# A change to a kernel

A Trainium2 kernel in Tile for eight cores. Each change is traced through the code before it is run; then its result is given, and at the end why.

## The inputs

From the reference program:

~~~python
D_MODEL = 1024
BATCH = 1
SEQ = 256
DEPTH = 1
MLSTM_HEADS = 4
MLSTM_HEAD_DIM = 256
MLSTM_WIDTH = MLSTM_HEADS * MLSTM_HEAD_DIM
MLSTM_CONV = 4
MLSTM_CHUNK = 64
MOBA_HEADS = 8
MOBA_HEAD_DIM = 128
MOBA_WIDTH = MOBA_HEADS * MOBA_HEAD_DIM
MOBA_BLOCK = 256
MOBA_TOPK = 3
MOBA_Q_CHUNK = 32
NUM_BUCKETS = 32
REL_MAX_DISTANCE = 128
D_FF = 2816
FFN_CONV = 3
ALPHA = (2 * DEPTH) ** 0.25
BETA = (8 * DEPTH) ** -0.25
LN_EPS = 1e-5
SPLIT_SIZES = (MLSTM_WIDTH, MLSTM_WIDTH, MLSTM_WIDTH, MLSTM_WIDTH,
               MLSTM_HEADS, MLSTM_HEADS,
               MOBA_WIDTH, MOBA_WIDTH, MOBA_WIDTH,
               D_MODEL, D_MODEL)
N_IN = 4 * MLSTM_WIDTH + 2 * MLSTM_HEADS + 3 * MOBA_WIDTH + 2 * D_MODEL
MLSTM_V_START = 2 * MLSTM_WIDTH
MLSTM_F_START = 4 * MLSTM_WIDTH + MLSTM_HEADS
MOBA_V_START = 4 * MLSTM_WIDTH + 2 * MLSTM_HEADS + 2 * MOBA_WIDTH
kernel_name = "hybrid_mlstm_moba_convffn_deepnorm"
~~~

The reference program's inputs, by name, type and shape, before any split over the cores:

~~~text
x: bfloat16 [1, 256, 1024]
w_in: bfloat16 [1, 1024, 9224]
b_in: bfloat16 [1, 9224]
conv_qk: bfloat16 [1, 4, 2048]
mlstm_norm: bfloat16 [1, 1024]
rel_bias: bfloat16 [32, 8]
w_branch_a: bfloat16 [1, 1024, 1024]
w_branch_b: bfloat16 [1, 1024, 1024]
w_out: bfloat16 [1, 1024, 1024]
ln1_g: bfloat16 [1, 1024]
ln1_b: bfloat16 [1, 1024]
w_up: bfloat16 [1, 1024, 5632]
conv_ffn: bfloat16 [1, 3, 5632]
w_down: bfloat16 [1, 2816, 1024]
ln2_g: bfloat16 [1, 1024]
ln2_b: bfloat16 [1, 1024]
~~~

## The kernel

This version passes the check below.

~~~python
import math
import ml_dtypes
import numpy as np
import concourse.bass as bass
import concourse.tile as tile
from concourse import mybir
BF = mybir.dt.bfloat16
F32 = mybir.dt.float32
ALU = mybir.AluOpType
ACTF = mybir.ActivationFunctionType
AX = mybir.AxisListType
ET = mybir.EngineType
GROUPS = [list(range(8))]
ALPHA = 2.0 ** 0.25
EPS = 1e-5
NEG = -1.0e30
OFF_Q, OFF_K, OFF_V, OFF_O, OFF_IF = 0, 1024, 2048, 3072, 4096
OFF_QB, OFF_KB, OFF_VB, OFF_GA, OFF_GB = 4104, 5128, 6152, 7176, 8200
FT = [(0, 128), (128, 128), (256, 96)]
def input_shard_spec():
    all8 = ("core_a", "core_b", "hbm")
    return {
        "mlstm_norm": (None, ("core_a", "core_b")),
        "rel_bias": (None, all8),
        "w_branch_a": (None, None, all8),
        "w_branch_b": (None, None, all8),
        "w_out": (None, None, all8),
        "w_down": (None, all8, None),
    }
def _onehot():
    n = np.arange(256, dtype=np.float32)
    nf = np.maximum(n, 16).astype(np.float32)
    large = 16 + (np.log(nf / np.float32(16)) / np.float32(math.log(8.0)) * np.float32(16)).astype(np.int32)
    large = np.minimum(large, 31)
    bucket = np.where(n < 16, n.astype(np.int32), large)
    t = np.zeros((33, 384), dtype=np.float32)
    for j in range(384):
        if j <= 255:
            t[bucket[255 - j], j] = 1.0
        else:
            t[32, j] = NEG
    return t.astype(ml_dtypes.bfloat16)
def kernel(tc: tile.TileContext, ins: dict, outs: list) -> None:
    nc = tc.nc
    V, S, G, PE, SP = nc.vector, nc.scalar, nc.gpsimd, nc.tensor, nc.sync
    x = ins["x"].rearrange("b s d -> (b s) d")
    w_in = ins["w_in"].rearrange("b d n -> (b d) n")
    b_in = ins["b_in"]
    out = outs[0].rearrange("b s d -> (b s) d")
    onehot_d = nc.inline_tensor(_onehot(), name="t5_onehot")
    with (
        tc.sbuf_pool(name="sb", bufs=1) as sb,
        tc.psum_pool(name="ps", bufs=7) as pp,
        tc.psum_pool(name="pd_", bufs=1) as dp,
        tc.manual_schedule(engines={ET.PE, ET.SP, ET.Activation, ET.DVE}),
    ):
        def st(shape, dt, name):
            return sb.tile(shape, dt, name=name)
        def bank(dt=F32):
            return pp.tile([128, 512 if dt == F32 else 1024], dt, name="bank", tag="bank")
        S.preload_act_table_set("natural_log_exp_and_others")
        x_sb = st([128, 2, 1024], BF, "x_sb")
        for t in range(2):
            SP.dma_start(out=x_sb[:, t, :], in_=x[t * 128:(t + 1) * 128, :])
        w3 = w_in.rearrange("(k p) n -> p k n", p=128)
        w_if = st([128, 8, 8], BF, "w_if")
        SP.dma_start(out=w_if[:], in_=w3[:, :, OFF_IF:OFF_IF + 8])
        bif = st([128, 8], BF, "bif")
        S.dma_start(out=bif[:], in_=b_in[:, OFF_IF:OFF_IF + 8].partition_broadcast(128))
        pid_a = S.partition_id()
        pid_s = SP.partition_id()
        head_a, head_s = pid_a // 2, pid_s // 2
        cqo = st([8, 256], BF, "cqo")
        S.dma_start(out=cqo[:], in_=ins["conv_qk"].rearrange("b t (a c) -> (b t a) c", c=1024)[:, bass.ds(head_a * 256, 256)])
        brow1 = st([1, 4, 256], BF, "brow1")
        S.dma_start(out=brow1[:], in_=b_in[:, 0:4096].rearrange("b (a c) -> b a c", c=1024)[:, :, bass.ds(head_a * 256, 256)])
        brow2 = st([1, 5, 128], BF, "brow2")
        S.dma_start(out=brow2[:], in_=b_in[:, 4104:9224].rearrange("b (a c) -> b a c", c=1024)[:, :, bass.ds(pid_a * 128, 128)])
        def wload(name, off, n):
            t = st([128, 8, n], BF, name)
            SP.dma_start(out=t[:], in_=w3[:, :, bass.ds(off, n)])
            return t
        def after(dma, prev):
            tc.add_manual_dep(dma.ins, prev.ins.name, mybir.DependencyInfo(mybir.DependencyClass.Sync, mybir.DependencyReason.DATA), reason="load behind exchange")
        wk = wload("wk", head_s * 256 + OFF_K, 256)
        wq = wload("wq", head_s * 256 + OFF_Q, 256)
        wkb = wload("wkb", pid_s * 128 + OFF_KB, 128)
        wqb = wload("wqb", pid_s * 128 + OFF_QB, 128)
        wo = wload("wo", head_s * 256 + OFF_O, 256)
        wv = wload("wv", head_s * 256 + OFF_V, 256)
        wz = st([128, 512], BF, "wz")
        V.memset(wz[:], 0.0)
        dum = dp.tile([128, 512], F32, name="dum")
        def warm(n, cols=256):
            for _ in range(n):
                PE.matmul(dum[:, 0:cols], lhsT=wz[:, 0:128], rhs=wz[:, 0:cols], start=True, stop=True)
        ident = st([128, 128], BF, "ident")
        G.memset(ident[:], 1.0)
        G.affine_select(ident[:], ident[:], [[-1, 128]], ALU.is_equal, 0.0, base=0, channel_multiplier=1)
        rb33 = st([33, 1], BF, "rb33")
        V.memset(rb33[:], 1.0)
        G.dma_start(out=rb33[0:32, :], in_=ins["rel_bias"][:, :])
        onehot = st([33, 384], BF, "onehot")
        G.dma_start(out=onehot[:], in_=onehot_d[:, :])
        ones_b = st([128, 128], BF, "ones_b")
        V.memset(ones_b[:], 1.0)
        half_b = st([1, 1], BF, "half_b")
        V.memset(half_b[:], 0.5)
        ones_f = st([128, 128], F32, "ones_f")
        V.memset(ones_f[:], 1.0)
        zeros = st([128, 256], BF, "zeros")
        V.memset(zeros[:], 0.0)
        neghalf = st([128, 2], F32, "neghalf")
        V.memset(neghalf[:], -0.5)
        epst = st([1, 1], F32, "epst")
        V.memset(epst[:], EPS)
        xT = st([128, 8, 259], BF, "xT")
        V.memset(xT[:, :, 0:3], 0.0)
        onesp = st([1, 259], BF, "onesp")
        V.memset(onesp[:], 1.0)
        V.memset(onesp[:, 0:3], 0.0)
        kpre = st([128, 2, 259], BF, "kpre")
        V.memset(kpre[:, :, 0:3], 0.0)
        vm = st([128, 2, 257], BF, "vm")
        V.memset(vm[:, :, 256:257], 1.0)
        ub = st([128, 2, 3, 258], BF, "ub")
        V.memset(ub[:, :, :, 0:2], 0.0)
        pid_v = V.partition_id()
        head_v, half_v = pid_v // 2, pid_v % 2
        oneso = st([1, 131], BF, "oneso")
        V.tensor_copy(oneso[:], onesp[:, bass.ds(half_v * 128, 131)])
        ident_f = st([128, 128], F32, "ident_f")
        V.tensor_copy(ident_f[:], ident[:])
        warm(7, 512)
        pid_g = G.partition_id()
        tri_f = st([128, 128], F32, "tri_f")
        G.affine_select(tri_f[:], ones_f[:], [[1, 128]], ALU.is_ge, 0.0, base=0, channel_multiplier=-1)
        maskt = st([128, 384], BF, "maskt")
        G.affine_select(maskt[:], wz[:, 0:384], [[1, 384]], ALU.is_ge, NEG, base=-128, channel_multiplier=-1)
        cf_r = st([3, 2, 352], BF, "cf_r")
        G.dma_start(out=cf_r[:], in_=ins["conv_ffn"].rearrange("b t (a f) -> (b t) a f", a=2)[:, :, bass.ds(pid_g * 352, 352)])
        ln1_r = st([16, 128], BF, "ln1_r")
        G.dma_start(out=ln1_r[0:8, :], in_=ins["ln1_g"].rearrange("b (n p) -> (b n) p", p=128))
        G.dma_start(out=ln1_r[8:16, :], in_=ins["ln1_b"].rearrange("b (n p) -> (b n) p", p=128))
        anti = st([128, 128], BF, "anti")
        G.affine_select(anti[:], ones_b[:], [[1, 128]], ALU.is_equal, 0.0, base=-127, channel_multiplier=1)
        gain = st([128, 256], BF, "gain")
        G.dma_start(out=gain[:], in_=ins["mlstm_norm"][:, :].partition_broadcast(128))
        g4 = st([128, 128], F32, "g4")
        G.memset(g4[:], 0.25)
        g4v = g4[:].rearrange("p (a b) -> p a b", b=4)
        G.affine_select(g4v, g4v, [[-4, 32], [0, 4]], ALU.is_ge, 0.0, base=0, channel_multiplier=1)
        G.affine_select(g4v, g4v, [[4, 32], [0, 4]], ALU.is_ge, 0.0, base=3, channel_multiplier=-1)
        for t in range(2):
            for kk in range(2):
                p = bank(BF)
                for k in range(4):
                    PE.transpose(p[:, k * 128:(k + 1) * 128], x_sb[:, t, (kk * 4 + k) * 128:(kk * 4 + k + 1) * 128], ident[:])
                eng = V.tensor_copy if kk == 0 else S.copy
                eng(xT[:, kk * 4:kk * 4 + 4, 3 + t * 128:3 + (t + 1) * 128], p[:, 0:512].rearrange("p (k t) -> p k t", k=4))
        msk = st([128, 2, 128], F32, "msk")
        V.tensor_copy(msk[:].rearrange("p i t -> p (i t)"), maskt[:, bass.ds(half_v * 128, 256)])
        tb = bank(BF)
        for ct in range(2):
            PE.transpose(tb[:, ct * 8:ct * 8 + 8], cqo[:, ct * 128:(ct + 1) * 128], ident[0:8, 0:8])
        taps = st([128, 2, 4, 2], F32, "taps")
        V.tensor_copy(taps[:].rearrange("p c t a -> p (c t a)"), tb[:, 0:16])
        own = st([128, 7], F32, "own")
        bo = bank()
        for c in range(2):
            PE.matmul(bo[:, c:c + 1], lhsT=brow1[:, 1, c * 128:(c + 1) * 128], rhs=ones_b[0:1, 0:1], start=True, stop=True)
        V.tensor_copy(own[:, 0:2], bo[:, 0:2])
        warm(5)
        dg = st([128, 2, 2, 4, 128], BF, "dg")
        def dgb(a, ct, eng):
            for j in range(4):
                if eng is V:
                    V.tensor_scalar(dg[:, a, ct, j], ident[:], taps[:, ct, j, a:a + 1], None, ALU.mult)
                else:
                    S.activation(dg[:, a, ct, j], ident[:], ACTF.Copy, scale=taps[:, ct, j, a:a + 1])
        dgb(1, 0, V)
        dgb(0, 0, S)
        fp = bank()
        for i in range(2):
            for k in range(8):
                PE.matmul(fp[:, i * 8:(i + 1) * 8], lhsT=xT[:, k, 3 + i * 128:3 + (i + 1) * 128], rhs=w_if[:, k, :], start=(k == 0), stop=(k == 7))
        warm(2)
        fi = st([128, 2, 8], F32, "fi")
        for i in range(2):
            V.tensor_tensor(fi[:, i], fp[:, i * 8:(i + 1) * 8], bif[:], ALU.add)
        fo = st([128, 2, 2], F32, "fo")
        V.tensor_copy(fo[:, :, 1:2], fi[:, :, bass.ds(head_v + 4, 1)])
        ab = st([128, 2], F32, "ab")
        V.scalar_tensor_tensor(ab[:], fo[:, :, 1], -1.0, fo[:, :, 1], ALU.mult, ALU.max)
        S.activation(ab[:], ab[:], ACTF.Exp, scale=-1.0)
        S.activation(ab[:], ab[:], ACTF.Ln, bias=1.0)
        tc.keep_in_program_order(S.preload_act_table_set("exp_and_others"))
        V.tensor_copy(fo[:, :, 0:1], fi[:, :, bass.ds(head_v, 1)])
        xo = st([128, 8, 131], BF, "xo")
        V.tensor_copy(xo[:], xT[:, :, bass.ds(half_v * 128, 131)])
        lf = st([128, 2], F32, "lf")
        V.scalar_tensor_tensor(lf[:], fo[:, :, 1], 0.0, ab[:], ALU.min, ALU.subtract)
        kT = st([128, 2, 256], BF, "kT")
        qpre = st([128, 2, 131], BF, "qpre")
        qT = st([128, 2, 128], BF, "qT")
        tk = st([128, 2, 256], F32, "tk")
        tq = st([128, 2, 128], F32, "tq")
        cvp = {}
        def kproj(ct):
            p = bank()
            for k in range(8):
                PE.matmul(p[:, 0:256], lhsT=wk[:, k, ct * 128:(ct + 1) * 128], rhs=xT[:, k, 3:259], start=(k == 0), stop=(k == 7))
            return p
        def kconv(ct):
            p2 = bank()
            for j in range(4):
                PE.matmul(p2[:, 0:256], lhsT=dg[:, 1, ct, j], rhs=kpre[:, ct, j:j + 256], start=(j == 0), stop=(j == 3))
            S.activation(tk[:, ct], p2[:, 0:256], ACTF.Tanh, scale=0.5)
            cvp[1, ct] = p2
        def kfin(ct):
            V.scalar_tensor_tensor(kT[:, ct], tk[:, ct], 1.0, cvp[1, ct][:, 0:256], ALU.add, ALU.mult)
        def qproj(ct):
            p = bank()
            for k in range(8):
                PE.matmul(p[:, 0:131], lhsT=wq[:, k, ct * 128:(ct + 1) * 128], rhs=xo[:, k, :], start=(k == 0), stop=False)
            PE.matmul(p[:, 0:131], lhsT=brow1[:, 0, ct * 128:(ct + 1) * 128], rhs=oneso[:], start=False, stop=True)
            S.copy(qpre[:, ct], p[:, 0:131])
        def qconv(ct):
            p2 = bank()
            for j in range(4):
                PE.matmul(p2[:, 0:128], lhsT=dg[:, 0, ct, j], rhs=qpre[:, ct, j:j + 128], start=(j == 0), stop=(j == 3))
            S.activation(tq[:, ct], p2[:, 0:128], ACTF.Tanh, scale=0.5)
            cvp[0, ct] = p2
        def qfin(ct):
            V.scalar_tensor_tensor(qT[:, ct], tq[:, ct], 1.0, cvp[0, ct][:, 0:128], ALU.add, ALU.mult)
        p = kproj(0)
        V.tensor_scalar(kpre[:, 0, 3:259], p[:, 0:256], own[:, 0:1], None, ALU.add)
        p = kproj(1)
        S.activation(kpre[:, 1, 3:259], p[:, 0:256], ACTF.Identity, bias=own[:, 1:2])
        bo2 = bank()
        for c, row in enumerate((brow2[:, 1, :], brow2[:, 0, :], brow2[:, 3, :], brow2[:, 4, :])):
            PE.matmul(bo2[:, c:c + 1], lhsT=row, rhs=half_b[:] if c > 1 else ones_b[0:1, 0:1], start=True, stop=True)
        bp = bank()
        PE.matmul(bp[:, 0:1], lhsT=tri_f[:], rhs=lf[:, 0:1], start=True, stop=True)
        PE.matmul(bp[:, 1:2], lhsT=tri_f[:], rhs=lf[:, 1:2], start=True, stop=False)
        PE.matmul(bp[:, 1:2], lhsT=ones_f[:], rhs=lf[:, 0:1], start=False, stop=True)
        dgb(1, 1, V)
        bcol = st([128, 2], F32, "bcol")
        V.tensor_copy(bcol[:], bp[:, 0:2])
        acol = st([128, 2], F32, "acol")
        V.tensor_tensor(acol[:], fo[:, :, 0], bcol[:], ALU.subtract)
        adg = st([128, 2, 128], F32, "adg")
        for i in range(2):
            V.tensor_scalar(adg[:, i], ident_f[:], acol[:, i:i + 1], None, ALU.mult)
        V.tensor_copy(own[:, 2:6], bo2[:, 0:4])
        nbo = st([128, 1], F32, "nbo")
        V.tensor_scalar(nbo[:], bcol[:, bass.ds(half_v, 1)], -1.0, None, ALU.mult)
        qproj(0)
        kconv(0)
        rp = bank()
        PE.matmul(rp[0:1, 0:384], lhsT=rb33[:], rhs=onehot[:], start=True, stop=True)
        rr = st([1, 384], BF, "rr")
        arow = bank()
        for i in range(2):
            PE.matmul(arow[:, i * 128:(i + 1) * 128], lhsT=ones_f[:], rhs=adg[:, i], start=True, stop=True)
        kfin(0)
        mrow = st([128, 256], F32, "mrow")
        V.tensor_tensor_scan(mrow[:], arow[:, 0:256], zeros[:], 0.0, ALU.max, ALU.max)
        qproj(1)
        kconv(1)
        qconv(0)
        dgb(0, 1, V)
        mo = st([128, 128], F32, "mo")
        V.tensor_copy(mo[:], mrow[:, bass.ds(half_v * 128, 128)])
        kfin(1)
        V.tensor_copy(rr[:], rp[0:1, 0:384])
        hank = st([128, 256], BF, "hank")
        rap = rr[:]
        SP.dma_start(out=hank[:], in_=bass.AP(tensor=rap.tensor, offset=rap.offset, ap=[list(rap.ap[0]), [1, 128], [1, 256]]))
        wvb = wload("wvb", pid_s * 128 + OFF_VB, 128)
        w_a = st([128, 4, 2, 128], BF, "w_a")
        SP.dma_start(out=w_a[:], in_=ins["w_branch_a"].rearrange("b (h p j) d -> p (b h) j d", p=128, j=2))
        w_b = st([128, 8, 128], BF, "w_b")
        SP.dma_start(out=w_b[:], in_=ins["w_branch_b"].rearrange("b (k p) d -> p (b k) d", p=128))
        wgb = wload("wgb", pid_s * 128 + OFF_GB, 128)
        wga = wload("wga", pid_s * 128 + OFF_GA, 128)
        qfin(0)
        for i in range(2):
            V.tensor_tensor(msk[:, 1 - i], msk[:, 1 - i], mo[:], ALU.subtract)
        kb = st([128, 256], BF, "kb")
        qb = st([128, 256], BF, "qb")
        p = bank()
        for k in range(8):
            PE.matmul(p[:, 0:256], lhsT=wkb[:, k, :], rhs=xT[:, k, 3:259], start=(k == 0), stop=(k == 7))
        qconv(1)
        S.activation(kb[:], p[:, 0:256], ACTF.Identity, bias=own[:, 2:3])
        mp = bank()
        PE.matmul(mp[:, 0:1], lhsT=mo[0:1, :], rhs=ones_f[0:1, 0:1], start=True, stop=True)
        dfl = st([128, 1], F32, "dfl")
        dd = st([128, 2, 128], F32, "dd")
        for i in range(2):
            S.activation(dd[:, i], msk[:, 1 - i], ACTF.Exp, bias=acol[:, i:i + 1])
        S.activation(dfl[:], mp[:, 0:1], ACTF.Exp, bias=nbo[:], scale=-1.0)
        qfin(1)
        p = bank()
        for k in range(8):
            PE.matmul(p[:, 0:256], lhsT=wqb[:, k, :], rhs=xT[:, k, 3:259], start=(k == 0), stop=(k == 7))
        V.tensor_scalar(qb[:], p[:, 0:256], own[:, 3:4], 128.0 ** -0.5, ALU.add, ALU.mult)
        tc2 = bank(BF)
        PE.transpose(tc2[:, 0:16], ln1_r[:], ident[0:16, 0:16])
        for a in range(2):
            for i, (f0, fn) in enumerate(FT):
                c0 = 16 + (a * 3 + i) * 4
                PE.transpose(tc2[0:fn, c0:c0 + 3], cf_r[:, a, f0:f0 + fn], ident[0:3, 0:3])
        pT = st([128, 2, 128], BF, "pT")
        for i in range(2):
            p = bank()
            for ct in range(2):
                PE.matmul(p[:, 0:128], lhsT=kT[:, ct, i * 128:(i + 1) * 128], rhs=qT[:, ct], start=(ct == 0), stop=(ct == 1))
            V.scalar_tensor_tensor(pT[:, i], p[:, 0:128], 1.0 / 64.0, dd[:, i], ALU.mult, ALU.mult)
        cfc = st([128, 24], F32, "cfc")
        for a in range(2):
            for i, (f0, fn) in enumerate(FT):
                c0 = (a * 3 + i) * 4
                S.copy(cfc[0:fn, c0:c0 + 3], tc2[0:fn, 16 + c0:16 + c0 + 3])
        gbc = st([128, 8, 2], BF, "gbc")
        S.copy(gbc[:, :, 0], tc2[:, 0:8])
        S.copy(gbc[:, :, 1], tc2[:, 8:16])
        po = bank()
        for k in range(8):
            PE.matmul(po[:, 0:256], lhsT=xo[:, k, 3:131], rhs=wo[:, k, :], start=(k == 0), stop=False)
        PE.matmul(po[:, 0:256], lhsT=ones_b[0:1, :], rhs=brow1[:, 3, :], start=False, stop=True)
        og = st([128, 256], F32, "og")
        S.activation(og[:], po[:, 0:256], ACTF.Tanh, scale=0.5)
        pr = st([128, 384], BF, "pr")
        pe_ = st([128, 384], F32, "pe_")
        sm = st([128, 2, 3], F32, "sm")
        pt = st([128, 384], BF, "pt")
        def msoft(i):
            n = 128 * (i + 1)
            o0 = 128 * i
            sc = bank()
            PE.matmul(sc[:, 0:n], lhsT=qb[:, i * 128:(i + 1) * 128], rhs=kb[:, 0:n], start=True, stop=False)
            PE.matmul(sc[:, 0:n], lhsT=anti[:], rhs=hank[:, 256 - n:256], start=False, stop=True)
            V.reduce_max(sm[:, i, 0:1], sc[:, 0:n], AX.X)
            V.tensor_scalar(sm[:, i, 0:1], sm[:, i, 0:1], -1.0, None, ALU.mult)
            S.activation(pe_[:, o0:o0 + n], sc[:, 0:n], ACTF.Exp, bias=sm[:, i, 0:1], accum_out=sm[:, i, 1:2])
        def msoft2(i):
            n = 128 * (i + 1)
            o0 = 128 * i
            V.reciprocal(sm[:, i, 2:3], sm[:, i, 1:2])
            V.tensor_scalar(pr[:, o0:o0 + n], pe_[:, o0:o0 + n], sm[:, i, 2:3], None, ALU.mult)
        msoft(0)
        msoft(1)
        V.scalar_tensor_tensor(og[:], og[:], 1.0, gain[:], ALU.add, ALU.mult)
        msoft2(0)
        msoft2(1)
        for i in range(2):
            p = bank()
            for k in range(8):
                PE.matmul(p[:, 0:256], lhsT=xT[:, k, 3 + i * 128:3 + (i + 1) * 128], rhs=wv[:, k, :], start=(k == 0), stop=False)
            PE.matmul(p[:, 0:256], lhsT=ones_b[0:1, :], rhs=brow1[:, 2, :], start=False, stop=True)
            S.copy(vm[:, i, 0:256], p[:, 0:256])
        tp = bank(BF)
        for j in range(3):
            PE.transpose(tp[:, j * 128:(j + 1) * 128], pr[:, j * 128:(j + 1) * 128], ident[:])
        V.tensor_copy(pt[:], tp[:, 0:384])
        pn = bank()
        for i in range(2):
            PE.matmul(pn[:, 0:257], lhsT=pT[:, i], rhs=vm[:, i, :], start=(i == 0), stop=(i == 1))
        dn = st([128, 4], F32, "dn")
        bst = st([128, 6], F32, "bst")
        V.bn_stats(bst[:], pn[:, 0:256])
        V.tensor_scalar(dn[:, 0:1], pn[:, 256:257], -1.0, dfl[:], ALU.mult, ALU.max)
        mv = st([128, 2], F32, "mv")
        V.bn_aggr(mv[:], bst[:])
        V.tensor_tensor(dn[:, 0:1], dn[:, 0:1], pn[:, 256:257], ALU.max)
        V.tensor_tensor(dn[:, 1:2], dn[:, 0:1], dn[:, 0:1], ALU.mult)
        V.scalar_tensor_tensor(dn[:, 2:3], dn[:, 1:2], EPS, mv[:, 1:2], ALU.mult, ALU.add)
        G.tensor_tensor(dn[:, 3:4], dn[:, 2:3], neghalf[:, 0:1], ALU.pow)
        yc = st([128, 256], F32, "yc")
        V.scalar_tensor_tensor(yc[:], pn[:, 0:256], mv[:, 0:1], og[:], ALU.subtract, ALU.mult)
        vb = st([128, 2, 128], BF, "vb")
        for i in range(2):
            p = bank()
            for k in range(8):
                PE.matmul(p[:, 0:128], lhsT=xT[:, k, 3 + i * 128:3 + (i + 1) * 128], rhs=wvb[:, k, :], start=(k == 0), stop=False)
            PE.matmul(p[:, 0:128], lhsT=ones_b[0:1, :], rhs=brow2[:, 2, :], start=False, stop=True)
            S.copy(vb[:, i], p[:, 0:128])
        yb = bank()
        PE.matmul(yb[:, 0:128], lhsT=vb[:, 0], rhs=pt[:, 0:128], start=True, stop=True)
        PE.matmul(yb[:, 128:256], lhsT=vb[:, 0], rhs=pt[:, 128:256], start=True, stop=False)
        PE.matmul(yb[:, 128:256], lhsT=vb[:, 1], rhs=pt[:, 256:384], start=False, stop=True)
        ysb = st([128, 256], BF, "ysb")
        ysb_i = S.copy(ysb[:], yb[:, 0:256])
        ya = st([128, 256], BF, "ya")
        V.tensor_scalar(ya[:], yc[:], dn[:, 3:4], 0.5, ALU.mult, ALU.mult)
        yt = bank(BF)
        yav = ya[:].rearrange("t (p j) -> t j p", j=2)
        for j in range(2):
            PE.transpose(yt[:, j * 128:(j + 1) * 128], yav[:, j, :], ident[:])
        ysa = st([128, 256], BF, "ysa")
        ysa_i = V.tensor_copy(ysa[:], yt[:, 0:256])
        V.tensor_copy(own[:, 6:7], gbc[:, bass.ds(pid_v, 1), 0])
        xa = st([128, 256], F32, "xa")
        V.tensor_scalar(xa[:], xT[:, bass.ds(pid_v, 1), 3:259].rearrange("p a t -> p (a t)"), ALPHA, None, ALU.mult)
        w_up = st([128, 8, 2, 352], BF, "w_up")
        wu3 = ins["w_up"].rearrange("b (k p) f -> p (b k) f", p=128)
        w_dn = st([128, 3, 1024], BF, "w_dn")
        wd2 = ins["w_down"].rearrange("b f d -> (b f) d")
        w_o = st([128, 8, 128], BF, "w_o")
        after(SP.dma_start(out=w_o[:], in_=ins["w_out"].rearrange("b (k p) d -> p (b k) d", p=128)), ysa_i)
        SP.dma_start(out=w_up[:, :, 0, :], in_=wu3[:, :, bass.ds(pid_s * 352, 352)])
        dgf = st([128, 2, 3, 3, 128], BF, "dgf")
        def dgf_build(i, a, eng):
            f0, fn = FT[i]
            for j in range(3):
                c0 = (a * 3 + i) * 4 + j
                if eng is S:
                    S.activation(dgf[0:fn, a, i, j], ident[0:fn, :], ACTF.Copy, scale=cfc[0:fn, c0:c0 + 1])
                else:
                    V.tensor_scalar(dgf[0:fn, a, i, j], ident[0:fn, :], cfc[0:fn, c0:c0 + 1], None, ALU.mult)
        ra_ = st([128, 8, 256], BF, "ra_")
        rb_ = st([128, 8, 256], BF, "rb_")
        rm = st([128, 8, 256], BF, "rm")
        rz = st([128, 8, 256], BF, "rz")
        rs = st([128, 8, 4], F32, "rs")
        r4 = st([128, 8, 256], BF, "r4")
        r5 = st([128, 2048], BF, "r5")
        with tc.collective(
            replica_groups=GROUPS,
            shared_outs=[ra_[:], rb_[:], rm[:], rz[:], rs[:], r4[:], r5[:]],
            sems=7,
        ) as cc:
            s1, s2, s3, s4, s5, s6, s7 = cc.sems
            def gather(dst, src, sem, pat="R p f -> S p R f", **kw):
                inc = cc.remote_dma_broadcast_einops(dst, src, remote_sem=sem, repeat=pat, **kw)
                cc.wait_inc(sem, inc, acquire=[dst])
            gather(rb_[:], ysb[:], s2)
            gather(ra_[:], ysa[:], s1)
            tg = st([128, 2, 256], F32, "tg")
            for a, w in ((0, wga), (1, wgb)):
                p = bank()
                for k in range(8):
                    PE.matmul(p[:, 0:256], lhsT=w[:, k, :], rhs=xT[:, k, 3:259], start=(k == 0), stop=(k == 7))
                S.activation(tg[:, a], p[:, 0:256], ACTF.Tanh, scale=0.5, bias=own[:, 4 + a:5 + a])
            for i in range(2):
                for a in range(2):
                    dgf_build(i, a, S if a else V)
            pb = bank()
            for k in range(8):
                PE.matmul(pb[:, 0:256], lhsT=w_b[:, k, :], rhs=rb_[:, k, :], start=(k == 0), stop=(k == 7))
            pa = bank()
            for k in range(8):
                h, j = k // 2, k % 2
                PE.matmul(pa[:, 0:256], lhsT=w_a[:, h, j, :], rhs=ra_[:, 2 * h:2 * h + 2, j * 128:(j + 1) * 128], start=(k == 0), stop=(k == 7))
            m1 = st([128, 256], F32, "m1")
            m2 = st([128, 256], F32, "m2")
            mg = st([128, 256], BF, "mg")
            V.scalar_tensor_tensor(m2[:], tg[:, 1], 1.0, pb[:, 0:256], ALU.add, ALU.mult)
            V.scalar_tensor_tensor(m1[:], tg[:, 0], 1.0, pa[:, 0:256], ALU.add, ALU.mult)
            mg_i = V.tensor_tensor(mg[:], m1[:], m2[:], ALU.add)
            gather(rm[:], mg[:], s3)
            after(SP.dma_start(out=w_up[:, :, 1, :], in_=wu3[:, :, bass.ds(pid_s * 352 + 2816, 352)]), mg_i)
            warm(16)
            pz = bank()
            for k in range(8):
                PE.matmul(pz[:, 0:256], lhsT=w_o[:, k, :], rhs=rm[:, k, :], start=(k == 0), stop=(k == 7))
            zb = st([128, 256], BF, "zb")
            V.scalar_tensor_tensor(zb[:], pz[:, 0:256], 0.5, xa[:], ALU.mult, ALU.add)
            zg = st([128, 256], BF, "zg")
            zg_i = V.tensor_scalar(zg[:], zb[:], own[:, 6:7], None, ALU.mult)
            gather(rz[:], zg[:], s4)
            after(SP.dma_start(out=w_dn[:, 0:2, :], in_=wd2[0:256, :].rearrange("(k p) d -> p k d", p=128)), zg_i)
            SP.dma_start(out=w_dn[0:96, 2, :], in_=wd2[256:352, :])
            g1row = st([128, 128], BF, "g1row")
            after(SP.dma_start(out=g1row[:], in_=ins["ln1_g"][:, bass.ds(pid_s * 128, 128)].partition_broadcast(128)), zg_i)
            b1row = st([128, 128], BF, "b1row")
            SP.dma_start(out=b1row[:], in_=ins["ln1_b"][:, bass.ds(pid_s * 128, 128)].partition_broadcast(128))
            g2 = st([128, 256], BF, "g2")
            b2 = st([128, 256], BF, "b2")
            for t, nm in ((g2, "ln2_g"), (b2, "ln2_b")):
                a = ins[nm].rearrange("b (q f) -> (b q) f", f=256)
                src = bass.AP(tensor=a.tensor, offset=a.offset, ap=[[0, 32], [256, 4], [1, 256]])
                SP.dma_start(out=t[:], in_=src)
            zq = st([128, 256], BF, "zq")
            S.activation(zq[:], zb[:], ACTF.Square)
            pst = bank()
            for a, src in ((0, zb), (1, zq)):
                for i in range(2):
                    PE.matmul(pst[:, a * 2 + i:a * 2 + i + 1], lhsT=src[:, i * 128:(i + 1) * 128], rhs=ones_b[:, 0:1], start=True, stop=True)
            sst = st([128, 4], F32, "sst")
            V.tensor_copy(sst[:], pst[:, 0:4])
            gather(rs[:], sst[:], s5)
            csb = bank()
            csg = bank()
            cu = st([2, 2, 352], BF, "cu")
            for a, c in ((0, csb), (1, csg)):
                for k in range(8):
                    PE.matmul(c[0:2, 0:352], lhsT=gbc[:, k, :], rhs=w_up[:, k, a, :], start=(k == 0), stop=(k == 7))
                V.tensor_copy(cu[:, a], c[0:2, 0:352])
            dgf_build(2, 0, S)
            dgf_build(2, 1, S)
            tot = st([128, 4], F32, "tot")
            V.reduce_sum(tot[:], rs[:].rearrange("p r f -> p f r"), AX.X)
            mu = st([128, 2, 2], F32, "mu")
            ve = st([128, 2], F32, "ve")
            msq = st([128, 2], F32, "msq")
            rstd = st([128, 2], F32, "rstd")
            V.tensor_scalar(mu[:, :, 0], tot[:, 0:2], -1.0 / 1024, None, ALU.mult)
            V.tensor_scalar(ve[:], tot[:, 2:4], 1.0 / 1024, EPS, ALU.mult, ALU.add)
            V.tensor_tensor(msq[:], mu[:, :, 0], mu[:, :, 0], ALU.mult)
            V.tensor_tensor(ve[:], ve[:], msq[:], ALU.subtract)
            G.tensor_tensor(rstd[:], ve[:], neghalf[:], ALU.pow)
            V.tensor_tensor(mu[:, :, 1], ve[:], rstd[:], ALU.mult)
            mr = st([128, 2], F32, "mr")
            V.tensor_tensor(mr[:], mu[:, :, 0], rstd[:], ALU.mult)
            rdg = st([128, 2, 128], F32, "rdg")
            for i in range(2):
                V.tensor_scalar(rdg[:, i], ident_f[:], rstd[:, i:i + 1], None, ALU.mult)
            hT = st([128, 3, 256], BF, "hT")
            ups = {}
            cvs = {}
            def up(i, a):
                f0, fn = FT[i]
                p = bank()
                for k in range(8):
                    PE.matmul(p[0:fn, 0:256], lhsT=w_up[:, k, a, f0:f0 + fn], rhs=rz[:, k, :], start=(k == 0), stop=False)
                ups[i, a] = p
            def corr(i, a):
                f0, fn = FT[i]
                PE.matmul(ups[i, a][0:fn, 0:256], lhsT=cu[:, a, f0:f0 + fn], rhs=mrw[:], start=False, stop=True)
                V.tensor_tensor(ub[0:fn, a, i, 2:258], ups[i, a][0:fn, 0:256], rrow[0:fn, :], ALU.mult)
            def conv(i, a):
                f0, fn = FT[i]
                p2 = bank()
                for j in range(3):
                    PE.matmul(p2[0:fn, 0:256], lhsT=dgf[0:fn, a, i, j, 0:fn], rhs=ub[0:fn, a, i, j:j + 256], start=(j == 0), stop=(j == 2))
                cvs[i, a] = p2
            def gate(i):
                f0, fn = FT[i]
                th = st([128, 256], F32, f"th{i}")
                S.activation(th[0:fn], cvs[i, 0][0:fn, 0:256], ACTF.Tanh, scale=0.5)
                V.scalar_tensor_tensor(th[0:fn], th[0:fn], 1.0, cvs[i, 0][0:fn, 0:256], ALU.add, ALU.mult)
                V.tensor_tensor(hT[0:fn, i], th[0:fn], cvs[i, 1][0:fn, 0:256], ALU.mult)
            up(0, 0)
            up(0, 1)
            up(1, 0)
            prr = bank()
            for i in range(2):
                PE.matmul(prr[0:2, 256 + i * 128:256 + (i + 1) * 128], lhsT=mu[:, i, :], rhs=ident_f[:], start=True, stop=True)
            for i in range(2):
                PE.matmul(prr[:, i * 128:(i + 1) * 128], lhsT=ones_f[:], rhs=rdg[:, i], start=True, stop=True)
            mrw = st([2, 256], BF, "mrw")
            S.copy(mrw[:], prr[0:2, 256:512])
            rrow = st([128, 256], F32, "rrow")
            V.tensor_copy(rrow[:], prr[:, 0:256])
            up(1, 1)
            corr(0, 0)
            corr(0, 1)
            up(2, 0)
            conv(0, 0)
            conv(0, 1)
            gate(0)
            corr(1, 0)
            corr(1, 1)
            up(2, 1)
            conv(1, 0)
            conv(1, 1)
            gate(1)
            corr(2, 0)
            corr(2, 1)
            zt = bank(BF)
            for i in range(2):
                PE.transpose(zt[:, i * 128:(i + 1) * 128], zb[:, i * 128:(i + 1) * 128], ident[:])
            x1 = st([128, 2, 128], F32, "x1")
            pdn = {}
            def down(t, n, i):
                f0, fn = FT[i]
                if i == 0:
                    pdn[t, n] = bank()
                PE.matmul(pdn[t, n][:], lhsT=hT[0:fn, i, t * 128:(t + 1) * 128], rhs=w_dn[0:fn, i, n * 512:(n + 1) * 512], start=(i == 0), stop=(i == 2))
            for i in range(2):
                S.activation(x1[:, i], zt[:, i * 128:(i + 1) * 128], ACTF.Identity, bias=mr[:, i:i + 1], scale=rstd[:, i:i + 1])
                G.tensor_tensor(x1[:, i], x1[:, i], g1row[:], ALU.mult)
                G.tensor_tensor(x1[:, i], x1[:, i], b1row[:], ALU.add)
            pd = st([128, 2, 1024], BF, "pd")
            for t in range(2):
                down(t, 0, 0)
                down(t, 1, 0)
            conv(2, 0)
            for n in range(2):
                down(0, n, 1)
            conv(2, 1)
            gate(2)
            for n in range(2):
                down(1, n, 1)
            for t in range(2):
                for n in range(2):
                    down(t, n, 2)
                    if n == 0:
                        S.mul(pd[:, t, 0:512], pdn[t, n][:], 0.5)
                    else:
                        V.tensor_scalar(pd[:, t, 512:1024], pdn[t, n][:], 0.5, None, ALU.mult)
            sl = pd[:, :, bass.ds(pid_v * 128, 128)]
            V.scalar_tensor_tensor(sl, x1[:], ALPHA, sl, ALU.mult, ALU.add)
            inc = cc.remote_dma_broadcast_einops(
                r4[:], pd[:].rearrange("p t (q f) -> p (t q) f", q=4), remote_sem=s6, rearrange="R (S p) j f -> S (p j) R f"
            )
            cc.wait_inc(s6, inc, acquire=[r4[:]])
            warm(18)
            pf = bank()
            for r in range(8):
                PE.matmul(pf[:, 0:256], lhsT=ident[:], rhs=r4[:, r, :], start=(r == 0), stop=(r == 7))
            bs2 = st([128, 6], F32, "bs2")
            V.bn_stats(bs2[:], pf[:, 0:256])
            mv2 = st([128, 3], F32, "mv2")
            V.bn_aggr(mv2[:, 0:2], bs2[:])
            V.scalar_tensor_tensor(mv2[:, 2:3], mv2[:, 0:1], mv2[:, 0:1], mv2[:, 1:2], ALU.mult, ALU.add)
            V.tensor_scalar(mv2[:, 1:2], mv2[:, 0:1], -1.0, None, ALU.mult)
            pq = bank()
            PE.matmul(pq[:, 0:3], lhsT=g4[:], rhs=mv2[:], start=True, stop=False)
            PE.matmul(pq[:, 2:3], lhsT=ones_f[0:1, :], rhs=epst[:], start=False, stop=True)
            st2 = st([128, 5], F32, "st2")
            V.tensor_copy(st2[:, 0:3], pq[:, 0:3])
            V.scalar_tensor_tensor(st2[:, 3:4], st2[:, 0:1], st2[:, 1:2], st2[:, 2:3], ALU.mult, ALU.add)
            G.tensor_tensor(st2[:, 4:5], st2[:, 3:4], neghalf[:, 0:1], ALU.pow)
            fc = st([128, 256], F32, "fc")
            V.scalar_tensor_tensor(fc[:], pf[:, 0:256], st2[:, 0:1], g2[:], ALU.subtract, ALU.mult)
            fo2 = st([128, 256], BF, "fo2")
            V.scalar_tensor_tensor(fo2[:], fc[:], st2[:, 4:5], b2[:], ALU.mult, ALU.add)
            gather(r5[:], fo2[:], s7, pat="R (p j) f -> S (R p) (j f)", sizes={"j": 8})
        SP.dma_start(out=out.rearrange("(t p) d -> p t d", p=128), in_=r5[:].rearrange("p (t d) -> p t d", t=2))
~~~

## The check

Each version is built for the chip and then run in the instruction-level simulator with its race detector on. The run must end, and the outputs must be finite and agree with the reference within bounds. A version can fail by a data race, a semaphore race, a deadlock, NaN or inf, wrong values, a read of memory that it has not written, or a refusal by the build. The simulator fills memory that was never written with NaN and refuses most reads of bytes that still belong to an earlier tile. Tile gives a tile its slot at its first write; tiles of one tag take their slots in the order in which the code first writes them, while other ready work may be reordered; a deadlock over slots is found when the kernel is built.

## Change 1, to the kernel above

~~~diff
--- before.py
+++ after.py
@@ -72,10 +72,12 @@
         head_a, head_s = pid_a // 2, pid_s // 2
         cqo = st([8, 256], BF, "cqo")
         S.dma_start(out=cqo[:], in_=ins["conv_qk"].rearrange("b t (a c) -> (b t a) c", c=1024)[:, bass.ds(head_a * 256, 256)])
-        brow1 = st([1, 4, 256], BF, "brow1")
-        S.dma_start(out=brow1[:], in_=b_in[:, 0:4096].rearrange("b (a c) -> b a c", c=1024)[:, :, bass.ds(head_a * 256, 256)])
-        brow2 = st([1, 5, 128], BF, "brow2")
-        S.dma_start(out=brow2[:], in_=b_in[:, 4104:9224].rearrange("b (a c) -> b a c", c=1024)[:, :, bass.ds(pid_a * 128, 128)])
+        brow1 = st([128, 4, 256], BF, "brow1")
+        V.memset(brow1[:], 0.0)
+        S.dma_start(out=brow1[0:1], in_=b_in[:, 0:4096].rearrange("b (a c) -> b a c", c=1024)[:, :, bass.ds(head_a * 256, 256)])
+        brow2 = st([128, 5, 128], BF, "brow2")
+        V.memset(brow2[:], 0.0)
+        S.dma_start(out=brow2[0:1], in_=b_in[:, 4104:9224].rearrange("b (a c) -> b a c", c=1024)[:, :, bass.ds(pid_a * 128, 128)])
         def wload(name, off, n):
             t = st([128, 8, n], BF, name)
             SP.dma_start(out=t[:], in_=w3[:, :, bass.ds(off, n)])
@@ -104,7 +106,7 @@
         G.dma_start(out=onehot[:], in_=onehot_d[:, :])
         ones_b = st([128, 128], BF, "ones_b")
         V.memset(ones_b[:], 1.0)
-        half_b = st([1, 1], BF, "half_b")
+        half_b = st([128, 1], BF, "half_b")
         V.memset(half_b[:], 0.5)
         ones_f = st([128, 128], F32, "ones_f")
         V.memset(ones_f[:], 1.0)
@@ -116,7 +118,7 @@
         V.memset(epst[:], EPS)
         xT = st([128, 8, 259], BF, "xT")
         V.memset(xT[:, :, 0:3], 0.0)
-        onesp = st([1, 259], BF, "onesp")
+        onesp = st([128, 259], BF, "onesp")
         V.memset(onesp[:], 1.0)
         V.memset(onesp[:, 0:3], 0.0)
         kpre = st([128, 2, 259], BF, "kpre")
@@ -127,7 +129,7 @@
         V.memset(ub[:, :, :, 0:2], 0.0)
         pid_v = V.partition_id()
         head_v, half_v = pid_v // 2, pid_v % 2
-        oneso = st([1, 131], BF, "oneso")
+        oneso = st([128, 131], BF, "oneso")
         V.tensor_copy(oneso[:], onesp[:, bass.ds(half_v * 128, 131)])
         ident_f = st([128, 128], F32, "ident_f")
         V.tensor_copy(ident_f[:], ident[:])
@@ -168,9 +170,12 @@
         own = st([128, 7], F32, "own")
         bo = bank()
         for c in range(2):
-            PE.matmul(bo[:, c:c + 1], lhsT=brow1[:, 1, c * 128:(c + 1) * 128], rhs=ones_b[0:1, 0:1], start=True, stop=True)
+            PE.matmul(bo[:, c:c + 1], lhsT=brow1[:, 1, c * 128:(c + 1) * 128], rhs=ones_b[:, 0:1], start=True, stop=True)
         V.tensor_copy(own[:, 0:2], bo[:, 0:2])
-        warm(5)
+        rp = bank()
+        PE.matmul(rp[0:1, 0:384], lhsT=rb33[:], rhs=onehot[:], start=True, stop=True)
+        rr = st([1, 384], BF, "rr")
+        warm(4)
         dg = st([128, 2, 2, 4, 128], BF, "dg")
         def dgb(a, ct, eng):
             for j in range(4):
@@ -178,6 +183,17 @@
                     V.tensor_scalar(dg[:, a, ct, j], ident[:], taps[:, ct, j, a:a + 1], None, ALU.mult)
                 else:
                     S.activation(dg[:, a, ct, j], ident[:], ACTF.Copy, scale=taps[:, ct, j, a:a + 1])
+        G.tensor_copy(rr[:], rp[0:1, 0:384])
+        hank = st([128, 256], BF, "hank")
+        rap = rr[:]
+        SP.dma_start(out=hank[:], in_=bass.AP(tensor=rap.tensor, offset=rap.offset, ap=[list(rap.ap[0]), [1, 128], [1, 256]]))
+        wvb = wload("wvb", pid_s * 128 + OFF_VB, 128)
+        w_a = st([128, 4, 2, 128], BF, "w_a")
+        SP.dma_start(out=w_a[:], in_=ins["w_branch_a"].rearrange("b (h p j) d -> p (b h) j d", p=128, j=2))
+        w_b = st([128, 8, 128], BF, "w_b")
+        SP.dma_start(out=w_b[:], in_=ins["w_branch_b"].rearrange("b (k p) d -> p (b k) d", p=128))
+        wgb = wload("wgb", pid_s * 128 + OFF_GB, 128)
+        wga = wload("wga", pid_s * 128 + OFF_GA, 128)
         dgb(1, 0, V)
         dgb(0, 0, S)
         fp = bank()
@@ -239,10 +255,9 @@
         S.activation(kpre[:, 1, 3:259], p[:, 0:256], ACTF.Identity, bias=own[:, 1:2])
         bo2 = bank()
         for c, row in enumerate((brow2[:, 1, :], brow2[:, 0, :], brow2[:, 3, :], brow2[:, 4, :])):
-            PE.matmul(bo2[:, c:c + 1], lhsT=row, rhs=half_b[:] if c > 1 else ones_b[0:1, 0:1], start=True, stop=True)
+            PE.matmul(bo2[:, c:c + 1], lhsT=row, rhs=half_b[:] if c > 1 else ones_b[:, 0:1], start=True, stop=True)
         bp = bank()
-        PE.matmul(bp[:, 0:1], lhsT=tri_f[:], rhs=lf[:, 0:1], start=True, stop=True)
-        PE.matmul(bp[:, 1:2], lhsT=tri_f[:], rhs=lf[:, 1:2], start=True, stop=False)
+        PE.matmul(bp[:, 0:2], lhsT=tri_f[:], rhs=lf[:], start=True, stop=False)
         PE.matmul(bp[:, 1:2], lhsT=ones_f[:], rhs=lf[:, 0:1], start=False, stop=True)
         dgb(1, 1, V)
         bcol = st([128, 2], F32, "bcol")
@@ -257,9 +272,6 @@
         V.tensor_scalar(nbo[:], bcol[:, bass.ds(half_v, 1)], -1.0, None, ALU.mult)
         qproj(0)
         kconv(0)
-        rp = bank()
-        PE.matmul(rp[0:1, 0:384], lhsT=rb33[:], rhs=onehot[:], start=True, stop=True)
-        rr = st([1, 384], BF, "rr")
         arow = bank()
         for i in range(2):
             PE.matmul(arow[:, i * 128:(i + 1) * 128], lhsT=ones_f[:], rhs=adg[:, i], start=True, stop=True)
@@ -273,17 +285,6 @@
         mo = st([128, 128], F32, "mo")
         V.tensor_copy(mo[:], mrow[:, bass.ds(half_v * 128, 128)])
         kfin(1)
-        V.tensor_copy(rr[:], rp[0:1, 0:384])
-        hank = st([128, 256], BF, "hank")
-        rap = rr[:]
-        SP.dma_start(out=hank[:], in_=bass.AP(tensor=rap.tensor, offset=rap.offset, ap=[list(rap.ap[0]), [1, 128], [1, 256]]))
-        wvb = wload("wvb", pid_s * 128 + OFF_VB, 128)
-        w_a = st([128, 4, 2, 128], BF, "w_a")
-        SP.dma_start(out=w_a[:], in_=ins["w_branch_a"].rearrange("b (h p j) d -> p (b h) j d", p=128, j=2))
-        w_b = st([128, 8, 128], BF, "w_b")
-        SP.dma_start(out=w_b[:], in_=ins["w_branch_b"].rearrange("b (k p) d -> p (b k) d", p=128))
-        wgb = wload("wgb", pid_s * 128 + OFF_GB, 128)
-        wga = wload("wga", pid_s * 128 + OFF_GA, 128)
         qfin(0)
         for i in range(2):
             V.tensor_tensor(msk[:, 1 - i], msk[:, 1 - i], mo[:], ALU.subtract)
@@ -295,7 +296,7 @@
         qconv(1)
         S.activation(kb[:], p[:, 0:256], ACTF.Identity, bias=own[:, 2:3])
         mp = bank()
-        PE.matmul(mp[:, 0:1], lhsT=mo[0:1, :], rhs=ones_f[0:1, 0:1], start=True, stop=True)
+        PE.matmul(mp[:, 0:1], lhsT=mo[:], rhs=ident_f[:, 0:1], start=True, stop=True)
         dfl = st([128, 1], F32, "dfl")
         dd = st([128, 2, 128], F32, "dd")
         for i in range(2):
@@ -329,7 +330,7 @@
         po = bank()
         for k in range(8):
             PE.matmul(po[:, 0:256], lhsT=xo[:, k, 3:131], rhs=wo[:, k, :], start=(k == 0), stop=False)
-        PE.matmul(po[:, 0:256], lhsT=ones_b[0:1, :], rhs=brow1[:, 3, :], start=False, stop=True)
+        PE.matmul(po[:, 0:256], lhsT=ones_b[:], rhs=brow1[:, 3, :], start=False, stop=True)
         og = st([128, 256], F32, "og")
         S.activation(og[:], po[:, 0:256], ACTF.Tanh, scale=0.5)
         pr = st([128, 384], BF, "pr")
@@ -359,7 +360,7 @@
             p = bank()
             for k in range(8):
                 PE.matmul(p[:, 0:256], lhsT=xT[:, k, 3 + i * 128:3 + (i + 1) * 128], rhs=wv[:, k, :], start=(k == 0), stop=False)
-            PE.matmul(p[:, 0:256], lhsT=ones_b[0:1, :], rhs=brow1[:, 2, :], start=False, stop=True)
+            PE.matmul(p[:, 0:256], lhsT=ones_b[:], rhs=brow1[:, 2, :], start=False, stop=True)
             S.copy(vm[:, i, 0:256], p[:, 0:256])
         tp = bank(BF)
         for j in range(3):
@@ -370,11 +371,11 @@
             PE.matmul(pn[:, 0:257], lhsT=pT[:, i], rhs=vm[:, i, :], start=(i == 0), stop=(i == 1))
         dn = st([128, 4], F32, "dn")
         bst = st([128, 6], F32, "bst")
+        V.tensor_scalar(dn[:, 0:1], pn[:, 256:257], -1.0, dfl[:], ALU.mult, ALU.max)
         V.bn_stats(bst[:], pn[:, 0:256])
-        V.tensor_scalar(dn[:, 0:1], pn[:, 256:257], -1.0, dfl[:], ALU.mult, ALU.max)
+        V.tensor_tensor(dn[:, 0:1], dn[:, 0:1], pn[:, 256:257], ALU.max)
         mv = st([128, 2], F32, "mv")
         V.bn_aggr(mv[:], bst[:])
-        V.tensor_tensor(dn[:, 0:1], dn[:, 0:1], pn[:, 256:257], ALU.max)
         V.tensor_tensor(dn[:, 1:2], dn[:, 0:1], dn[:, 0:1], ALU.mult)
         V.scalar_tensor_tensor(dn[:, 2:3], dn[:, 1:2], EPS, mv[:, 1:2], ALU.mult, ALU.add)
         G.tensor_tensor(dn[:, 3:4], dn[:, 2:3], neghalf[:, 0:1], ALU.pow)
@@ -385,7 +386,7 @@
             p = bank()
             for k in range(8):
                 PE.matmul(p[:, 0:128], lhsT=xT[:, k, 3 + i * 128:3 + (i + 1) * 128], rhs=wvb[:, k, :], start=(k == 0), stop=False)
-            PE.matmul(p[:, 0:128], lhsT=ones_b[0:1, :], rhs=brow2[:, 2, :], start=False, stop=True)
+            PE.matmul(p[:, 0:128], lhsT=ones_b[:], rhs=brow2[:, 2, :], start=False, stop=True)
             S.copy(vb[:, i], p[:, 0:128])
         yb = bank()
         PE.matmul(yb[:, 0:128], lhsT=vb[:, 0], rhs=pt[:, 0:128], start=True, stop=True)
~~~

### Trace

1. The hunks in order.
 - `brow1`, `brow2`: grow from 1 to 128 partitions, memset by V, DMA into row 0.
 - `half_b`, `onesp`, `oneso`: grow to 128 partitions.
 - `bo` matmuls: K goes from 1 to 128, with `ones_b[:, 0:1]`.
 - `rp` bank, its matmul and `rr` move up before `dg`; `warm(5)` becomes `warm(4)`.
 - `G.tensor_copy(rr[:], rp[0:1, 0:384])` replaces `V.tensor_copy`; `hank` and five weight loads move up on SP.
 - `bo2` matmuls: K=128.
 - `bp`: two matmuls with start merge into one over columns 0:2, followed by an accumulate on column 1.
 - Old places of `rp`, `rr`, `hank` and the loads are removed.
 - `mp`: `mo[:]` against `ident_f[:, 0:1]`.
 - `po`, `vm` and `vb` bias matmuls: K=128.
 - `dn`/`bn_stats` order changes.

2. `brow1`: `V.memset(brow1[:], 0.0)` writes all 128 partitions, then `S.dma_start(out=brow1[0:1], ...)` writes partition 0. Could the memset land after the DMA? Both write the same tile, so Tile records a write-after-write dependency and supplies the semaphore. The source is `[1, 4, 256]` and `brow1[0:1]` has shape `[1, 4, 256]`. `brow2[0:1]` is `[1, 5, 128]` against 9224-4104 = 5120 = 5·1024, five groups of 128. Shapes agree.

3. K=128 bias products. For `bo`, the sum over partitions p of `brow1[p,1,c]*1` has row 0 holding the bias and rows 1 to 127 holding zero, so the value is the bias. `bo2` uses `half_b[128,1]` for c > 1, memset to 0.5 over all partitions, and the same holds. `po`, `vm` and `vb` use lhsT `ones_b[:]` as [128,128] and rhs [128,256] or [128,128]; again only row 0 contributes. In `qproj`, `brow1[:, 0, ...]` is now K=128 and the rhs is `oneso[:]`, [128,131]; the two contraction sizes match because `oneso` grew as well. `onesp` is memset over 128 partitions, then its first three columns are zeroed. The copy with `half_v*128` spans at most 128+131 = 259 columns. Every operand is written before its read.

4. Are other users of the grown tiles left at one partition? The uses of `brow1` are rows 0, 1, 2 and 3; `brow2` rows are 0, 1, 2, 3 and 4. Each pairs with a 128-partition operand. `epst` remains [1,1] and pairs with `ones_f[0:1, :]`, both K=1. The set is consistent.

5. Space: the bytes per partition are unchanged for tiles that only gain partitions, since a short tile already reserves its bytes on every partition. `hank` and the weights only move. Growth is zero.

6. The `rp` move. `rp = bank()` is taken after `bo`; `rb33` is written by `V.memset(rb33[:], 1.0)` and the G DMA into rows 0:32, and `onehot` by a G DMA, both earlier in the text. The matmul writes `rp[0:1, 0:384]`, K=33, 384 fp32 = 1536 bytes, within one 2 KiB bank. The operands are ready in program order.

7. The reader of that bank: `G.tensor_copy(rr[:], rp[0:1, 0:384])`. `rp` comes from `bank()`, which is `pp.tile(...)`, and `pp` is `tc.psum_pool(name="ps", bufs=7)`. So the source lies in PSUM. `G` is bound by `V, S, G, PE, SP = nc.vector, nc.scalar, nc.gpsimd, nc.tensor, nc.sync`, so the instruction is a GpSimd one. Is that operand legal? The Trainium skill's page "PSUM — Partial Sum Buffer" states that GpSimd has neither a read nor a write port to PSUM, and that an operation of it with a PSUM operand is rejected by the verifier in the compiler back end. Could Tile choose another engine? The call names `nc.gpsimd` and not `nc.any`, so the engine is fixed. Do other G instructions in the passing code touch PSUM? `G.tensor_tensor(dn[:, 3:4], dn[:, 2:3], neghalf[:, 0:1], ALU.pow)` and those on `rstd`, `x1` and `st2` use `st(...)` tiles from `sb`; the `affine_select` calls use `ident`, `ones_f`, `wz`, `ones_b` and `g4`, also SBUF. This is the only G instruction with a PSUM operand. The operand is illegal on every schedule and without dependence on data.

8. The SP order after the move. `hank` waits for `rr` at the head of the later loads, so `wvb`, `w_a`, `w_b`, `wgb` and `wga` queue behind it. The producers of `rr` are `rb33`, `onehot`, the PE matmul and the copy. PE reaches that matmul after transposes needing `x_sb` and `bo` needing `brow1`; the SP loads of `wk` through `wv` precede `hank` on SP. None of them needs a load behind `hank`, so no cycle forms. `hank` reads `rr` at 127+255 = 382, below 384.

9. Bank slots: `rp` is now the user after `bo`. It is released by the copy of `rr`, which waits only for the matmul; the tag has 7 slots and the order of first writes follows the code. No later write of that tag is needed for the release.

10. `bp`: the first matmul, `bp[:, 0:2]`, starts with clearing and `stop=False`; the second accumulates `ones_f` times `lf[:, 0:1]` on column 1. Column 0 gets tri·lf0, column 1 gets tri·lf1 plus total lf0. The only matmul that writes column 0 has `stop=False`; the skill's page says the last flag has no observable effect on hardware. The values equal the old ones.

11. `mp`: lhsT `mo[:]` [128,128] against `ident_f[:, 0:1]`, whose only nonzero is in row 0, gives `mo[0, m]` at partition m, as before. `mo` is finite, being a running max started from 0.0, so no zero-times-inf arises. `ident_f` was written by V early.

12. `dn`: the max with `dfl` comes first, then `bn_stats`, then the max with `pn[:, 256:257]`. `bst` and `dn[:, 0:1]` are independent, and `mv` is used only afterwards. The result is the same.

13. Forecast: all the widened biases, the `bp` merge, `mp` and the reordering hold. The one fault is `G.tensor_copy(rr[:], rp[0:1, 0:384])`, a GpSimd read of PSUM that its hardware cannot do. It is certain before anything runs, so the build should refuse the kernel.

Verdict before the run: the build refuses it (chance of passing: 3 in 100).

### Result

The version was refused by the build.

~~~text
ValueError: I-249 (InstTensorCopy): ins[0], tensor 'bank_241', is in PSUM, which the Pool engine (nc.gpsimd) cannot read or write, and the compiler refuses it. Issue this instruction on nc.vector or nc.scalar, or give it a tensor in SBUF
~~~

## Trying a fix

Step 7 found this fault. The message's InstTensorCopy is `G.tensor_copy(rr[:], rp[0:1, 0:384])`, and its ins[0], 'bank_241', is `rp` from `bank()`. The moved copy needs an engine with a PSUM port; `V`, which issued it before the change, has one.

~~~diff
--- before.py
+++ after.py
@@ -184,5 +184,5 @@
                 else:
                     S.activation(dg[:, a, ct, j], ident[:], ACTF.Copy, scale=taps[:, ct, j, a:a + 1])
-        G.tensor_copy(rr[:], rp[0:1, 0:384])
+        V.tensor_copy(rr[:], rp[0:1, 0:384])
         hank = st([128, 256], BF, "hank")
         rap = rr[:]
~~~

VectorE can read `rp`, and no other G instruction takes a PSUM tile. The new risk is V's fixed order: the copy now stands before `dgb(1, 0, V)` and waits for PE, whose matmul needs `rb33`, `onehot` and the earlier `bo`. None of these waits for a later V instruction, so no cycle forms. The slots of `bank` stay within 7. The open stop on `bp` column 0 has the form that `pq` already uses. Chance of passing: 93 in 100.

The patched version passed the check.

The run confirms that the copy on `V` is accepted, and that early `rp`, `rr` and `hank`, the widened biases, merged `bp`, `mp` and the `dn` order pass together; none was tested alone, and the patched version was not run on a chip. The patch cures the fault. It gives up a little freedom on `V`, whose `dgb(1, 0, V)` now stands behind a copy that waits for PE; `S.copy` would be another place.

## Why change 1 failed

The rule that decides the case is in the PSUM page of the Trainium skill: GpSimd can neither read nor write PSUM, while the Vector and Scalar engines can read it. `G` is a fixed engine, not a choice left to Tile. Before the change the line was `V.tensor_copy(rr[:], rp[0:1, 0:384])`, which reads the same PSUM source on an engine that has a port to it.

On a chip. The build refuses this version, so no program exists and nothing reaches a chip.

The trace in hindsight. Step 7 decided it, by following `rp` through `bank()` to the PSUM pool and `G` to `nc.gpsimd`. The numbers it rests beside hold: 384 fp32 are 1536 bytes in one 2 KiB bank, the `hank` read ends at index 382 below 384, and 5 times 1024 is 5120. The refusal alone said nothing of the widened bias products, the merged `bp` matmul, `mp` or the `dn` order. The patched version keeps all of these and passes, so the doubts of steps 2 to 4 and 10 to 12 are settled for the check as a whole. It also keeps the early `rp` and the order of the loads on SP, with the copy on the Vector engine, so steps 8 and 9 are settled only in that form.

To carry over. When a copy is moved to another engine, follow each operand back to its pool: `nc.gpsimd` may take SBUF tiles, but a copy whose source or destination is from a PSUM pool has to stay on the Vector or Scalar engine.
